# A change to a kernel

A Trainium2 kernel in Tile. Each change is traced through the code before it is run; then its result is given, and at the end why.

## The inputs

From the reference program:

~~~python
D_MODEL = 1024
BATCH = 1
SEQ = 1024
DEPTH = 2
CHUNK = 64
N_EVEN = (DEPTH + 1) // 2
N_ODD = DEPTH // 2
EPS = 1e-6
S5_WIDTH = D_MODEL
S5_GROUP = 16
S5_GROUPS = S5_WIDTH // S5_GROUP
S5_STATE = 64
RET_HEADS = 8
RET_DK = D_MODEL // (2 * RET_HEADS)
RET_DV = D_MODEL // RET_HEADS
RET_QK = RET_HEADS * RET_DK
RET_WIDTH = RET_HEADS * RET_DV
ROPE_BASE = 10000.0
AB_IN = 2 * S5_WIDTH + 2 * RET_QK + 2 * RET_WIDTH
AB_MIX = S5_WIDTH + RET_WIDTH
CONV_WIDTH = D_MODEL
CONV_K = 31
C_IN = 3 * CONV_WIDTH
kernel_name = 'hybrid_s5_retention_conformer_conv'
_drawn_inputs = setup_inputs
def setup_inputs(seed: int = 0) -> dict:
    key = jax.random.key(seed)
    ks = jax.random.split(key, 24)
    f32 = jnp.float32
    nrm = lambda k, shape, s: jax.random.normal(k, shape, f32) * s
    G, N, H = S5_GROUPS, S5_STATE, S5_GROUP
    a_re = -0.5 + nrm(ks[4], (N_EVEN, G, N), 0.01)
    a_im = math.pi * jnp.arange(N, dtype=f32)[None, None, :] + nrm(ks[5], (N_EVEN, G, N), 0.01)
    log_dt = jax.random.uniform(ks[6], (N_EVEN, G), f32, math.log(1e-3), math.log(1e-1))
    return {
        'x': nrm(ks[0], (BATCH, SEQ, D_MODEL), 1.0),
        'norm_g': 1.0 + nrm(ks[1], (DEPTH, D_MODEL), 0.01),
        'final_g': 1.0 + nrm(ks[2], (D_MODEL,), 0.01),
        'w_in_ab': nrm(ks[3], (N_EVEN, D_MODEL, AB_IN), D_MODEL ** -0.5),
        's5_a_re': a_re,
        's5_a_im': a_im,
        's5_log_dt': log_dt,
        's5_b_re': nrm(ks[7], (N_EVEN, G, N, H), (2.0 * H) ** -0.5),
        's5_b_im': nrm(ks[8], (N_EVEN, G, N, H), (2.0 * H) ** -0.5),
        's5_c_re': nrm(ks[9], (N_EVEN, G, H, N), (2.0 * N) ** -0.5),
        's5_c_im': nrm(ks[10], (N_EVEN, G, H, N), (2.0 * N) ** -0.5),
        's5_d': nrm(ks[11], (N_EVEN, S5_WIDTH), 1.0),
        's5_glu_w': nrm(ks[12], (N_EVEN, S5_WIDTH, S5_WIDTH), S5_WIDTH ** -0.5),
        's5_glu_b': nrm(ks[13], (N_EVEN, S5_WIDTH), 0.01),
        'w_out_ab': nrm(ks[14], (N_EVEN, AB_MIX, D_MODEL), AB_MIX ** -0.5),
        'w_in_c': nrm(ks[15], (N_ODD, D_MODEL, C_IN), D_MODEL ** -0.5),
        'conv_w': nrm(ks[16], (N_ODD, CONV_K, CONV_WIDTH), CONV_K ** -0.5),
        'conv_b': nrm(ks[17], (N_ODD, CONV_WIDTH), 0.01),
        'conv_ln_g': 1.0 + nrm(ks[18], (N_ODD, CONV_WIDTH), 0.01),
        'conv_ln_b': nrm(ks[19], (N_ODD, CONV_WIDTH), 0.01),
        'w_out_c': nrm(ks[20], (N_ODD, CONV_WIDTH, D_MODEL), CONV_WIDTH ** -0.5),
    }
def setup_inputs(seed=0):
    import zlib
    import numpy as np
    out = dict(_drawn_inputs(seed))
    spreads = {}
    factors = {'norm_g': 5.542,
     'final_g': 30.85,
     's5_a_re': 64.0,
     's5_a_im': 50.504,
     's5_log_dt': 51.168,
     's5_b_re': 64.0,
     's5_b_im': 64.0,
     's5_c_re': 64.0,
     's5_c_im': 64.0,
     's5_glu_b': 8.0,
     'conv_b': 8.0,
     'conv_ln_g': 49.534,
     'conv_ln_b': 47.93}
    for name, (base, spread) in spreads.items():
        noise = np.random.default_rng([zlib.crc32(name.encode()), seed]).standard_normal(out[name].shape)
        drawn = base * np.exp(spread * noise) if base else spread * noise
        out[name] = __import__('jax').numpy.asarray(drawn.astype(out[name].dtype))
    for name, factor in factors.items():
        out[name] = (out[name] * factor).astype(out[name].dtype)
    return out
~~~

## The kernel

This version passes the check below. Parts that the changes do not touch are left out, as marked.

~~~python
import math
from contextlib import ExitStack, nullcontext, contextmanager
from itertools import chain, islice
import numpy as np
import concourse.bass as bass
import concourse.tile as tile
from concourse import mybir
from concourse.masks import make_identity
F32 = mybir.dt.float32
F32R = mybir.dt.float32r
I32 = mybir.dt.int32
AF = mybir.ActivationFunctionType
ALU = mybir.AluOpType
PSUM = bass.MemoryType.PSUM
DRAM = bass.MemoryType.DRAM
P = 128
D = 1024
T = 1024
KB = 8
HALF = 512
NH = 8
EPS = 1e-6
# ... lines 23 to 29 stand in the diff
G0 = 3
TP = 6
FIRST, MID, LOWS = 8, 15, 9
Y_ORDER = tuple(range(8)), (0, 2, 4, 6, 5, 7, 1, 3)
AHEAD = (0, 1, 2)
P_ORDER = ([(1, nb) for nb in range(4)] + [(2, nb) for nb in range(4)] +
           [(i, nb) for i in (6, 7) for nb in range(4)] + [(4, nb) for nb in range(4)])
V_ORDER = (1, 2, 6, 7, 3, 4, 5)
V_NG0, V_NG1, V_FG, V_GLUB, V_CB, V_LNG, V_LNB = range(7)
class Halves:
    def __init__(self, tiles):
        self.tiles = [t[:].rearrange("p (k n) -> p k n", k=KB // 2) for t in tiles]
    def __getitem__(self, i):
        p, kb, n = i
        return self.tiles[kb // (KB // 2)][p, kb % (KB // 2), n]
class Trunk:
    TAPS = (8, 7)
    def __init__(self, ctx, tc, A, out, dbg=None):
        self.ctx, self.tc, self.nc, self.A, self.out = ctx, tc, tc.nc, A, out
        self.dbg = dbg or {}
    def pool(self, name, bufs=1, space=None, stack=None, side=None):
# ... lines 51 to 55 left out
        return (stack or self.ctx).enter_context(self.tc.tile_pool(name=name, bufs=bufs, **kw))
    def bank(self, name, aux=True):
        p = self.ps_aux if aux else self.ps_mm
        return p.tile([P, HALF], F32, name=name, tag="aux" if aux else "mm")
    def vec(self, which, kb):
        return self.vecs[:, which * KB + kb: which * KB + kb + 1]
    def plan(self):
        A = self.A
        seq = [(A["w_ab"][nb], f"u{nb}") for nb in range(8)]
        seq += [(A["w_ab"][nb], f"g{nb}") for nb in range(8, 24)]
        for p in range(4):
            seq += [(A["w_ab"][28 + p], f"k{p}"), (A["w_ab"][24 + p], f"q{p}")]
            if p == 0:
                seq += [(None, f"V{i}_{j}") for i in V_ORDER for j in range(2)]
        seq += [(A["w_glu"][nb], f"glu{nb}") for nb in range(8)]
        def wo(*names):
            return [(None, n) for n in names]
        def ab(h):
            return [q for nb in range(8) for q in ((A["w_c"][8 + nb], f"cb{nb}_{h}"),
# ... lines 75 to 77 left out
        seq += wo(*(f"p{i}_{nb}" for i, nb in P_ORDER)) + wo("p5_0", "p3_0") + ab(0)
        seq += wo(*(f"p{i}_{nb}" for nb in range(1, 4) for i in (5, 3)))
        seq += cg(0, range(G0)) + ab(1) + cg(0, range(G0, 8))
        seq += cg(1, range(G0))
        seq += [(A["w_out_c"][nb], f"woc{nb}_{h}") for h in range(2) for nb in range(8)]
        self.wseq, self.wissued, self.wgot = seq, {}, 0
        self.low_load, self.early_low = {}, None
        self.ws_d, self.vs_d, self.xt_d = {}, {}, {}
        self.wnames, self.lo_d = {n for _, n in seq}, {}
    def wnext(self, name, ahead=2):
        assert self.wseq[self.wgot][1] == name, (self.wseq[self.wgot][1], name)
        for i in range(self.wgot, min(self.wgot + ahead + 1, len(self.wseq))):
            if i not in self.wissued:
                self.wissued[i] = self.wload(*self.wseq[i])
        self.wgot += 1
        return self.wissued.pop(self.wgot - 1)
    def wload(self, src, name):
# ... lines 95 to 101 left out
        tiles = None
        with (self.at(190000) if name == "cg3_0" else
# ... lines 104 to 110 left out
    def wload_again(self, src, name, low):
        nc = self.nc
        wf = self.wp.tile([P, D], F32, name=f"wf_{name}", tag="wf", bufs=3)
        wh = self.wp.tile([P, KB, P], F32R, name=f"wh_{name}", tag="wh", bufs=3)
# ... lines 115 to 126 left out
        wl = self.wp.tile([P, KB, P], F32R, name=f"wl_{name}", tag="wl", bufs=3)
# ... lines 128 to 130 left out
    def wload_f32(self, src, name):
        wf = self.wp.tile([P, D], F32, name=f"wf_{name}", tag="wf", bufs=3)
        self.nc.sync.dma_start(wf[:], src if len(src.shape) == 2 else src.rearrange("p k n -> p (k n)"))
        return wf
    def wload_split(self, wf, name, e):
        wh = self.wp.tile([P, KB, P], F32R, name=f"wh_{name}", tag="wh", bufs=3)
        wl = self.wp.tile([P, KB, P], F32R, name=f"wl_{name}", tag="wl", bufs=3)
# ... lines 138 to 142 left out
        i, nb = int(name[1]), int(name[3])
# ... lines 144 to 149 left out
    def value_sums(self, pool, k):
# ... lines 151 to 155 left out
        a11, s3, s2, s4 = (t[:] for t in a)
        for i in (7, 6, 3, 5):
            if (i, j) not in self.vs_d:
                self.vs_d[i, j] = self.dram.tile([P, D], F32, name=f"vs{i}_{j}")
        e.tensor_tensor(s3, a11, s3, op=ALU.subtract)
        e.tensor_tensor(s2, s2, s3, op=ALU.subtract)
        e.tensor_tensor(s4, s4, s2, op=ALU.subtract)
        e.tensor_tensor(a11, a11, s2, op=ALU.add)
        for i, t in ((7, s3), (6, s2), (3, s4), (5, a11)):
            self.nc.sync.dma_start(self.vs_d[i, j][:, c], t)
    def input_sums(self, pool, kb):
        nc, a = self.nc, []
        for q, tag in enumerate(("wa", "wb", "wc", "wd")):
            a.append(pool.tile([P, HALF], F32, name=f"xa{q}_{kb}", tag=tag, bufs=2))
            nc.sync.dma_start(a[q][:], self.A["xT"][kb + 4 * (q // 2), :, q % 2 * HALF:(q % 2 + 1) * HALF])
        return kb, [t[:] for t in a]
    def input_sums_made(self, kb, a):
        nc, v = self.nc, self.nc.vector
        x11, x12, x21, x22 = a
        g1, g2 = self.vec(V_NG0, kb), self.vec(V_NG0, kb + 4)
        nc.scalar.mul(x11, x11, g1)
        nc.scalar.mul(x12, x12, g1)
        v.tensor_tensor(x11, x12, x11, op=ALU.subtract)
        v.scalar_tensor_tensor(x12, x22, g2, x12, op0=ALU.mult, op1=ALU.subtract)
        v.scalar_tensor_tensor(x22, x22, g2, x11, op0=ALU.mult, op1=ALU.subtract)
        v.scalar_tensor_tensor(x21, x21, g2, x22, op0=ALU.mult, op1=ALU.subtract)
        for i, t in ((2, x22), (3, x12), (4, x21), (1, x11)):
            if i not in self.xt_d:
                self.xt_d[i] = self.dram.tile([4, P, HALF], F32, name=f"xt{i}")
            nc.sync.dma_start(self.xt_d[i][kb], t)
    def weight_low(self, pool, k, tags, bufs, e=None, cast=None):
        bufs = bufs if type(bufs) is tuple else (bufs, bufs)
        nm, nb, h = ("cb", "ca")[k % 2], k // 4, k // 2 % 2
        key, c = f"{nm}{nb}", slice(h * HALF, (h + 1) * HALF)
        src = self.A["w_c"][nb + 8 * (nm == "cb")].rearrange("p k n -> p (k n)")
        f = pool.tile([P, HALF], F32, name=f"lf_{k}", tag=tags[k % 2][0], bufs=bufs[0])
        hi = pool.tile([P, HALF], F32R, name=f"lh_{k}", tag=tags[k % 2][1], bufs=bufs[1])
        self.nc.sync.dma_start(f[:], src[:, c])
        (self.nc.gpsimd.tensor_copy if cast else self.nc.scalar.copy)(hi[:], f[:])
        (e or self.nc.vector).tensor_tensor(hi[:], f[:], hi[:].bitcast(F32), op=ALU.subtract)
        if key not in self.lo_d:
            self.lo_d[key] = self.dram.tile([P, D], F32, name=f"lo_{key}")
        self.nc.sync.dma_start(self.lo_d[key][:, c], hi[:].bitcast(F32))
    def weight_sums(self, pool, k):
        nb, c = k // 2, slice(k % 2 * HALF, (k % 2 + 1) * HALF)
# ... lines 201 to 204 left out
        a11, s3, s2, s4 = (t[:] for t in a)
        for i in (7, 6, 3, 5):
            if (i, nb) not in self.ws_d:
                self.ws_d[i, nb] = self.dram.tile([P, D], F32, name=f"ws{i}_{nb}")
        v.tensor_tensor(s3, a11, s3, op=ALU.subtract)
        v.tensor_tensor(s2, s2, s3, op=ALU.subtract)
        v.tensor_tensor(s4, s4, s2, op=ALU.subtract)
        v.tensor_tensor(a11, a11, s2, op=ALU.add)
        for i, t in ((7, s3), (6, s2), (3, s4), (5, a11)):
            self.nc.sync.dma_start(self.ws_d[i, nb][:, c], t)
    def wload_pieces(self, src, name, pieces, lo):
        nc = self.nc
        wf = self.wp.tile([P, D], F32, name=f"wf_{name}", tag="wf", bufs=3)
        wh = self.wp.tile([P, KB, P], F32R, name=f"wh_{name}", tag="wh", bufs=3)
        wl = self.wp.tile([P, KB, P], F32R, name=f"wl_{name}", tag="wl", bufs=3)
        yield wh, wl
        fl = "p k n -> p (k n)"
        for i in range(pieces):
            c = slice(i * D // pieces, (i + 1) * D // pieces)
            nc.sync.dma_start(wf[:, c], src.rearrange(fl)[:, c])
            h = wh[:].rearrange(fl)[:, c]
            nc.scalar.copy(h, wf[:, c])
            lo[i].tensor_tensor(wl[:].rearrange(fl)[:, c], wf[:, c], h.bitcast(F32), op=ALU.subtract)
            yield
    def mm3(self, ps, w, kb, x, start, stop):
        nc = self.nc
        wh, wl = w
        xh, xl = x
# ... lines 233 to 250 stand in the diff
    def run(self):
        tc, nc, A = self.tc, self.nc, self.A
        self.ps_mm = self.pool("ps_mm", 3, PSUM)
        self.cp = self.pool("cp")
        self.wp = self.pool("wp")
        self.opA = self.pool("opA", 16)
        self.dram = self.pool("dram", 1, DRAM)
# ... lines 258 to 266 left out
        nc.scalar.copy(self.warm[:], self.ones[:, 0:1])
# ... lines 268 to 271 left out
        self.gs_d = dt("gs_d", [D, T])
        self.gr_d = dt("gr_d", [D, T])
        self.yn_d = dt("yn_d", [D, T])
        self.yr_d = dt("yr_d", [D, T])
        self.x1_d = dt("x1_d", [D, T])
        self.ux_d = dt("ux_d", [D, HALF])
        with ExitStack() as mid:
            self.mid = self.pool("mid", 1, stack=mid)
            self.ps_aux = self.pool("ps_aux", 5, PSUM, stack=mid)
# ... lines 281 to 286 left out
    def layer0_front(self, st):
        tc, nc, A = self.tc, self.nc, self.A
        sp = self.pool("s5c", 1, stack=st)
        uv = self.pool("uv", 1, stack=st)
        early = ExitStack()
        ev = self.pool("ev", 1, stack=early)
        xs = [[None] * KB for _ in range(2)]
# ... lines 294 to 313 stand in the diff
                    nc.scalar.activation(acc[h][:], xt[kb][h], AF.Square)
                return
            sq = ev.tile([P, T], F32, name=f"sq_{kb}", tag="sq", bufs=2)
            nc.scalar.activation(sq[:], xt[kb][:], AF.Square)
            for h in range(2):
                c = slice(h * HALF, (h + 1) * HALF)
                nc.vector.tensor_tensor(ssum[:, c] if kb == KB - 1 else acc[h][:], acc[h][:], sq[:, c], op=ALU.add)
        idle = self.bank("idle")
        for _ in range(WARM):
            nc.tensor.matmul(idle[:, :P], self.ones[:], self.ones[:], start=True, stop=True)
        acc = [self.bank(f"ss{h}") for h in range(2)]
        def x_split(kb, h, t, g):
            xh = self.op_tile(self.opA, f"A{h}", f"xh_{kb}_{h}")
            xl = self.op_tile(self.opA, f"A{h}", f"xl_{kb}_{h}")
            cast = nc.scalar.mul(xh[:], t, g)
            split = nc.vector.scalar_tensor_tensor(xl[:], t, g, xh[:].bitcast(F32), op0=ALU.mult, op1=ALU.subtract)
# ... lines 330 to 369 stand in the diff
        rps = acc[1]
        self.token_sums([(rps, ssum[:])])
        r_mm = [self.first_stat, self.last_stat]
        self.rsqrt(self.Rtok[:], rps[:].rearrange("p (b x) -> p b x", x=64)[:, :, 0], 1.0 / D)
        for h in range(2):
            rp = acc[h]
            self.spread(rp[:], self.Rtok[:, 4 * h:4 * h + 4])
            nc.scalar.copy(self.R[:, h * HALF:(h + 1) * HALF], rp[:])
            r_mm += [self.first_spread, self.last_spread]
# ... lines 379 to 390 stand in the diff
            ut = uv.tile([P, 8, P], F32, name=f"ut_{nb}", tag="ut", bufs=2)
            def evac(h, ps):
                r = self.R[:, h * HALF:(h + 1) * HALF]
                self.u_evac[nb] = nc.vector.tensor_tensor(
                    ut[:, ::-1, h * 64:(h + 1) * 64], ps[:].rearrange("p (m j) -> p j m", j=8),
# ... lines 396 to 402 stand in the diff
        def gate_block(nb, w, dst):
            gt = uv.tile([P, T], F32, name=f"gt_{nb}", tag="ut", bufs=2)
            def evac(h, ps):
                c = slice(h * HALF, (h + 1) * HALF)
                self.gate_evac = nc.vector.tensor_tensor(gt[:, c], ps[:], self.R[:, c], op=ALU.mult)
                nc.scalar.activation(gt[:, c], gt[:, c], AF.Silu)
            scaled(nb, w, f"g{nb}", evac)
            k = nb % 8
            nc.sync.dma_start(dst[k * P:(k + 1) * P], gt[:])
        for nb in range(3):
            u_block(nb)
        with self.tc.issue_after(xdma.ins), self.tc.issue_after(r_done.ins):
            zero = ev.tile([P, P], F32, name="zero")
# ... lines 416 to 418 left out
            self.s5_params(sp, ev)
# ... lines 420 to 422 left out
        sums = self.pool("sums", 1, stack=st)
        self.s5 = self.pool("s5w", 1, stack=st)
        for nb in range(5, 8):
# ... lines 426 to 428 left out
        for nb in range(8, 24):
# ... lines 430 to 435 left out
            gate_block(nb, self.wnext(f"g{nb}"), self.gs_d if nb < 16 else self.gr_d)
# ... lines 437 to 444 left out
            with self.tc.issue_after(self.gate_evac.ins):
                if nb in (9, 11):
                    odd = self.input_sums(sums, nb - 9)
                elif nb in (10, 12):
                    self.input_sums_made(*self.input_sums(sums, nb - 9))
                elif 13 <= nb < 21:
                    self.weight_sums(sums, nb - 13)
        w, self.k0 = self.wnext("k0"), [self.bank(f"mm_k0_{h}", aux=False) for h in range(2)]
        for h in range(2):
            self.gemm(self.k0[h][:], w, xs[h])
        self.s5_out(7)
    def square_sum(self, pool, t, nb, h, key, accs):
        nc = self.nc
        tag = "sacc" if nb == 0 else "cs" if (key, nb, h) == ("s1", KB - 1, 0) else "ev"
        sq = pool.tile([P, HALF], F32, name=f"{key}q{nb}_{h}", tag=tag, bufs=4 if tag == "ev" else 1)
        nc.scalar.activation(sq[:], t[:], AF.Square)
        if nb == 0:
            accs[(key, h)] = [sq[:]]
        elif nb < KB - 1:
            a = accs[(key, h)][0]
            nc.gpsimd.tensor_tensor(a, a, sq[:], op=ALU.add)
        else:
            accs[(key, h)].append(sq[:])
# ... lines 468 to 474 left out
    def at(self, priority):
# ... lines 476 to 482 left out
    def token_sums(self, terms):
        terms = [(ps[:, b * 64:(b + 1) * 64], a[:, b * P:(b + 1) * P]) for ps, a in terms
                 for b in range(a.shape[1] // P)]
        for i, (o, a) in enumerate(terms):
            self.last_stat = self.nc.tensor.matmul(o, a, self.ones[:, :64], start=i == 0, stop=i == len(terms) - 1)
            if i == 0:
                self.first_stat = self.last_stat
# ... lines 490 to 495 left out
        nb = r4.shape[1]
# ... lines 497 to 501 left out
    def rstd(self, parts, pool, name, idle=0, banks=None):
        nc = self.nc
        n = parts[0].shape[1]
        nb = n // P
        bank = (lambda nm: banks.tile([P, HALF], F32, name=nm, tag="cn")) if banks else self.bank
        ps = bank(f"{name}_ps")
        self.token_sums([(ps, a) for a in parts])
        if idle:
            wait = self.bank(f"{name}_wait", aux=False)
# ... lines 511 to 519 left out
    def s5_params(self, sp, tp):
        nc, A = self.nc, self.A
        v = nc.vector
        n_ = [0]
        NP = 32
# ... lines 525 to 530 left out
        def ts(o, a, s1, op0, s2=None, op1=None):
# ... lines 532 to 543 left out
        are, aim, ldt = prm[:, 0, :], prm[:, 1, :], prm[:, 2, :]
# ... lines 545 to 572 left out
        live = t()
# ... lines 574 to 600 left out
        sq = t((2, NP))
# ... lines 602 to 622 left out
        def cmul(orr, oi, ar, ai, brr, bii, shape, eng=v):
            t1, t2, t3, t4 = t(shape), t(shape), t(shape), t(shape)
# ... lines 625 to 689 left out
        x2 = [tp.tile([P, 2, NP, 16], F32, name=f"s5bb{i}", tag="sq", bufs=2) for i in range(2)]
# ... lines 691 to 729 left out
    def s5_states(self, B):
# ... lines 731 to 744 left out
        V = []
# ... lines 746 to 800 left out
        ps = [self.bank(f"y{g2}_{B}") for g2 in range(2)]
# ... lines 802 to 825 left out
    def retention(self, st):
        nc, A = self.nc, self.A
# ... lines 828 to 846 left out
        for pair in range(4):
            if pair == 0:
                with ExitStack() as vst:
                    V = self.ret_values(self.pool("vp", 1, stack=vst))
# ... lines 851 to 864 left out
            ahead = pair in AHEAD and self.ret_proj(pair + 1)
# ... lines 866 to 871 left out
        nc, A, rp = self.nc, self.A, self.r0
# ... lines 873 to 907 left out
    def ret_values(self, vp):
# ... lines 909 to 929 left out
        spare = [tuple(vp.tile([P, HALF], F32R, name=f"xt{q}{kb}") for q in "hl") for kb in range(4)]
        xs = {1: self.xs[0][:4], 2: self.xs[0][4:], 3: self.xs[1][4:], 6: fetch(2, x12), 7: fetch(3, spare)}
        for n, i in enumerate(V_ORDER):
# ... lines 933 to 936 left out
            for j in range(2):
                wh, wl = (t[:].rearrange("p (k a) n -> p k (a n)", a=4) for t in self.wnext(f"V{i}_{j}"))
# ... lines 939 to 1057 left out
            on = rp.tile([P, 4, P], F32, name=f"on_{h}_{hf}", tag="on", bufs=3)
# ... lines 1059 to 1082 left out
    def split(self, src, hi, lo, eng, behind=None):
# ... lines 1084 to 1086 left out
    def layer0_back_and_layer1(self, st):
        nc, A = self.nc, self.A
# ... lines 1089 to 1091 left out
        self.ps_aux = self.pool("ps_aux1", 1, PSUM, stack=st)
# ... lines 1093 to 1095 left out
        def load_split(src, name, halves):
            res = [{}, {}]
            def put(kb, h, f):
                a, b = (self.op_tile(self.opA, f"A{h}", f"{name}{q}{kb}_{h}") for q in "hl")
# ... lines 1100 to 1106 left out
            for h in range(2):
                for n, kb in enumerate(Y_ORDER[h]):
# ... lines 1109 to 1111 left out
                    else:
                        if n % 2 == 0:
                            f2 = self.wp.tile([P, 2, HALF], F32, name=f"{name}f{kb}_{h}", tag="wf", bufs=3)
# ... lines 1115 to 1127 left out
        for nb, h in [(0, 0), (1, 0), (0, 1), (1, 1)] + [(nb, h) for nb in range(2, 6) for h in range(2)] + [(6, 0), (7, 0), (6, 1), (7, 1)]:
# ... lines 1129 to 1132 left out
            yn = lp.tile([P, HALF], F32, name=f"yn{nb}_{h}", tag="ev", bufs=4)
# ... lines 1134 to 1162 left out
            glu_end = v.scalar_tensor_tensor(t2f[nb][:], sg0.pop(nb)[:], 0.5, t3f[nb][:], op0=ALU.mult, op1=ALU.add)
        def operand(name, tag, f):
            a, b = (self.op_tile(opB if tag[0] == "B" else self.opA, tag, f"{name}{q}") for q in "hl")
# ... lines 1166 to 1170 left out
        def less(name, kb, h, tag):
            f = yr_load(f"{name}f" if h else f"{name}g", kb, h)
            v.tensor_tensor(f[:], f[:], t2f[kb][:], op=ALU.subtract)
# ... lines 1174 to 1178 left out
        def x_load(src, name, tag="ld"):
            xt = lp.tile([P, HALF], F32, name=name, tag=tag, bufs=2)
            nc.sync.dma_start(xt[:], src)
            return xt
        hx = [None, None]
        accs, kept = {}, {}
        def x1_done(i, nb, h, ps, xt, x0=None):
            t = lp.tile([P, HALF], F32, name=f"x1_{nb}_{h}", **({"tag": "xs", "bufs": 2} if i == KB - 1 else
                                                                {"tag": "ev", "bufs": 4}))
            if i == KB - 1:
                kept[h] = nb, t
            self.evac = v.tensor_tensor(t[:], ps[:], xt[:], op=ALU.add)
# ... lines 1191 to 1193 left out
            self.square_sum(lp, t, i, h, "s1", accs)
        def x_tile(nb, h, tag="ld"):
            return x_load(A["xT"][nb, :, hs(h)], f"xr{nb}_{h}", tag)
        SIDE = ("cs", "pilot", "cq", "sq")
        def side(name, nb):
            return lp.tile([P, HALF], F32, name=f"{name}{nb}", tag=SIDE[nb], bufs=1)
        def w_out_first():
            nc.scalar.activation(self.warm[:], self.ones[:, 0:1], AF.Sqrt)
            m1, u2, u3, yr0, t2, t3, t4 = {}, {}, {}, None, None, None, None
            for i, nb in P_ORDER:
                w = self.wnext(f"p{i}_{nb}")
# ... lines 1205 to 1208 left out
                if (i, nb) == (2, 1):
                    t3 = behind(self.evac, lambda kb: operand(f"t3{kb}", "B0", t3f[kb][:]))
                if (i, nb) == (6, 0):
                    t4 = behind(self.evac, lambda kb: less("yr0", kb, 0, "A0"))
                ps = self.bank(f"mm_w{i}{nb}", aux=False)
                self.gemm(ps[:], w, {1: ys0, 2: yr0, 6: t2, 7: t3, 4: t4}[i])
                if i == 1:
                    m1[nb] = side("m1", nb)
                    m1_copy = nc.scalar.copy(m1[nb][:], ps[:])
                elif i == 2:
                    x1_done(nb, nb, 0, ps, m1[nb], x_tile(nb, 0))
                elif i == 6:
                    t = u2[nb] = lp.tile([P, HALF], F32, name=f"u2_{nb}", tag="u", bufs=5)
                    self.evac = v.tensor_tensor(t[:], ps[:], m1.pop(nb)[:], op=ALU.add)
                elif i == 7:
                    t, t2x = lp.tile([P, HALF], F32, name=f"u3_{nb}", tag="u", bufs=5), u2.pop(nb)
                    self.evac = v.tensor_tensor(t[:], ps[:], t2x[:], op=ALU.add)
                    u3[nb] = side("u3x", nb)
                    gp.tensor_tensor(u3[nb][:], t[:], x_tile(nb + 4, 0, "xs")[:], op=ALU.add)
                    with self.at(100500):
                        for z, r in ((t2x, nb), (t, nb + 4)):
                            gp.tensor_tensor(z[:], z[:], x_tile(r, 1)[:], op=ALU.add)
                            nc.sync.dma_start(self.ux_d[rows(r)], z[:])
                else:
                    x1_done(nb + 4, nb + 4, 0, ps, u3.pop(nb))
                if (1, 1) <= (i, nb) <= (6, 0):
                    with self.tc.issue_after(m1_copy.ins):
                        lows(1)
                if (i, nb) == (6, 3):
# ... lines 1238 to 1247 stand in the diff
            w = self.wnext(f"p3_{nb}")
            ps = self.bank(f"mm_w3{nb}", aux=False)
            self.gemm(ps[:], w, self.yr1, hold3)
            x1_done(2 * nb + 1, nb, 1, ps, t)
        def h1(h):
            rp = self.rstd(accs[("s1", h)], lp, f"r1_{h}")
            res = []
            for kb in range(KB):
# ... lines 1256 to 1258 left out
                n = t if h else ps_cv.tile([P, HALF], F32, name=f"xn{kb}_{h}", tag="cv")
# ... lines 1260 to 1264 left out
                a, b = (self.op_tile(self.opA, f"A{h}", f"h1{q}{kb}_{h}") for q in "hl")
                g = self.vec(V_NG1, kb)
                nc.scalar.mul(a[:], n[:], g)
                v.scalar_tensor_tensor(b[:], n[:], g, a[:].bitcast(F32), op0=ALU.mult, op1=ALU.subtract)
# ... lines 1269 to 1273 left out
        def ab(h):
            for nb in range(8):
                wb = self.wnext(f"cb{nb}_{h}")
                pb = self.bank(f"mm_b{nb}_{h}", aux=False)
                with self.tc.issue_after(self.last_mm.ins) if nb == 1 else nullcontext():
                    self.gemm(pb[:], wb, hx[h])
                sg = lp.tile([P, HALF], F32, name=f"sb{nb}_{h}", tag="ev", bufs=4)
                nc.scalar.activation(sg[:], pb[:], AF.Tanh, scale=0.5)
                wa = self.wnext(f"ca{nb}_{h}")
                pa = self.bank(f"mm_a{nb}_{h}", aux=False)
                self.gemm(pa[:], wa, hx[h])
# ... lines 1285 to 1287 left out
                else:
                    nc.scalar.copy(u[:, :PADW], tail[:, nb, :])
                v.scalar_tensor_tensor(u[:, PADW:], sg[:], 1.0, pa[:], op0=ALU.add, op1=ALU.mult)
                if h == 0:
                    nc.scalar.copy(tail[:, nb, :], u[:, HALF:])
                ub[h][nb] = u
        def gates(halves, nbs, hold={}):
            for nb in nbs:
                wg = self.wnext(f"cg{nb}_{halves[0]}")
                for h in halves:
                    pg = self.bank(f"mm_g{nb}_{h}", aux=False)
                    self.gemm(pg[:], wg, hx[h], hold.get(nb) if len(halves) == 1 else None)
                    sg = lp.tile([P, HALF], F32, name=f"sgg{nb}_{h}", tag="ev", bufs=4)
# ... lines 1301 to 1306 left out
        cv = [[None] * 8 for _ in range(2)]
# ... lines 1308 to 1310 left out
        def conv(h, n2):
            accs_, outs, us, s0s = [], [], [], []
            late = h == 0 and n2 == 0
            for nb in (n2, n2 + 1):
                u = ub[h][nb]
                with self.at(105000 + 100000 * h + 100 * nb):
                    s0 = lp.tile([P, HALF], F32, name=f"tp{nb}_{h}_0", tag="tp", bufs=TP)
                    nc.scalar.activation(s0[:], u[:, 0:HALF], AF.Identity, scale=cw[:, nb, 0:1],
                                         bias=self.vec(V_CB, nb))
# ... lines 1320 to 1325 left out
                acc = ps_cv.tile([P, HALF], F32, name=f"cv{nb}_{h}", tag="cv")
                if not late:
                    with self.at(105000 + 100000 * h + 100 * nb):
                        nc.scalar.copy(acc[:], s0[:])
                accs_.append(acc)
                outs.append(opB.tile([P, HALF], F32, name=f"co{nb}_{h}", tag="B0"))
            for k in range(NT[h], CONV_K):
                for i, nb in enumerate((n2, n2 + 1)):
# ... lines 1334 to 1337 left out
                    if k == CONV_K - 1 and n2 >= 4:
                        v.tensor_tensor(accs_[i][:], accs_[i][:], pilot[h][:], op=ALU.subtract)
# ... lines 1340 to 1343 left out
            cv[h][n2:n2 + 2] = outs
        def conv_pilot(h):
            sm = lp.tile([P, HALF], F32, name=f"cs_{h}", tag="cs", bufs=1)
            gp.tensor_tensor(sm[:], cv[h][0][:], cv[h][1][:], op=ALU.add)
            gp.tensor_tensor(sm[:], sm[:], cv[h][2][:], op=ALU.add)
            sr = lp.tile([P, HALF], F32R, name=f"csr_{h}", tag="pilot", bufs=1)
            gp.tensor_tensor(sr[:], sm[:], cv[h][3][:], op=ALU.add)
# ... lines 1351 to 1355 left out
        def csquare(h, nb):
            sq = (self.opA.tile([P, HALF], F32, name=f"cvq{nb}_{h}", tag="A1") if h else
                  lp.tile([P, HALF], F32, name=f"cvq{nb}_{h}", tag="sq", bufs=1))
            nc.scalar.activation(sq[:], cv[h][nb][:], AF.Square)
            return sq
        def conv_center(h):
            acc = lp.tile([P, HALF], F32, name=f"cq_{h}", tag="cq", bufs=1)
            for nb in range(4):
                c = cv[h][nb]
                gp.tensor_tensor(c[:], c[:], pilot[h][:], op=ALU.subtract)
                if nb == 0:
                    nc.scalar.activation(acc[:], c[:], AF.Square)
                else:
                    gp.tensor_tensor(acc[:], acc[:], csquare(h, nb)[:], op=ALU.add)
            sm = lp.tile([P, HALF], F32, name=f"cs2_{h}", tag="cs", bufs=1)
            accs[("cv", h)] = sm, acc
        def conv_sums(h, n2):
            sm, acc = accs[("cv", h)]
            for nb in (n2, n2 + 1):
                if nb == 5:
                    gp.tensor_tensor(sm[:], cv[h][4][:], cv[h][5][:], op=ALU.add)
                elif nb == 6:
                    gp.tensor_tensor(sm[:], sm[:], cv[h][6][:], op=ALU.add)
                if nb < 7:
                    gp.tensor_tensor(acc[:], acc[:], csquare(h, nb)[:], op=ALU.add)
        def conv_norm(h):
            sm, acc = accs[("cv", h)]
            st = ps_cv.tile([P, HALF], F32, name=f"cst_{h}", tag="cn")
            q7 = csquare(h, 7)
            s1, s2 = st[:, 0:256], st[:, 256:512]
            if h == 0:
                gp.tensor_tensor(sm[:], sm[:], cv[h][7][:], op=ALU.add)
# ... lines 1388 to 1394 stand in the diff
            nc.scalar.activation(q4, st4[:, 0, :, 0], AF.Square, scale=1.0 / D)
            nc.scalar.mul(d4, st4[:, 0, :, 0], 1.0 / D)
            v.scalar_tensor_tensor(v4, st4[:, 1, :, 0], 1.0 / D, q4, op0=ALU.mult, op1=ALU.subtract)
            self.rsqrt(r4, v4)
            v.tensor_tensor(d4, d4, r4, op=ALU.mult)
            Rp = ps_cv.tile([P, HALF], F32, name=f"cR_{h}", tag="cn")
            self.spread(Rp[:], r4)
            Dp = ps_cv.tile([P, HALF], F32, name=f"cD_{h}", tag="cn")
            self.spread(Dp[:], d4)
            self.norm_mm[h] = self.last_stat, self.last_spread
            R = lp.tile([P, HALF], F32, name=f"RL_{h}", tag="cq", bufs=1)
            dl = lp.tile([P, HALF], F32, name=f"dl_{h}", tag="cs", bufs=1)
            for nb in range(8):
                c = cv[h][nb]
                e1, e = (v, gp) if h == 0 else (gp, gp) if nb in (3, 5, 7) else (v, v)
                z = ps_cv.tile([P, HALF], F32, name=f"zz{nb}_{h}", tag="cv") if e is v else c
                e1.tensor_tensor(z[:], c[:], (R if e1 is gp else Rp)[:], op=ALU.mult)
                if nb == 0:
                    nc.scalar.copy(R[:], Rp[:])
                    nc.scalar.copy(dl[:], Dp[:])
                e.tensor_tensor(z[:], z[:], dl[:], op=ALU.subtract)
                nc.scalar.activation(z[:], z[:], AF.Silu, scale=self.vec(V_LNG, nb), bias=self.vec(V_LNB, nb))
# ... lines 1417 to 1422 left out
                a, b = (self.op_tile(*pt, f"z{q}{nb}_{h}") for q in "hl")
# ... lines 1424 to 1427 left out
        def w_out_c(h, nb, cols, hold=None):
            w = self.wnext(f"woc{nb}_{h}")
            tag, bufs = ("tp", TP) if h and nb > 4 else ("ld", 2)
            xt = lp.tile([P, HALF], F32, name=f"x1l{nb}_{h}", tag=tag, bufs=bufs)
            with self.tc.issue_after(self.early_low.ins) if h and nb > 4 else nullcontext():
                nc.sync.dma_start(xt[:], self.x1_d[rows(nb), hs(h)])
            t = self.opA.tile([P, HALF], F32, name=f"x2_{nb}_{h}", tag=f"A{h}")
            sq = lp.tile([P, HALF], F32, name=f"s2q{nb}_{h}", tag="sacc" if nb == 0 else "ev",
                         bufs=1 if nb == 0 else 4)
            final[h].append((t, sq))
            def part(c):
                ps = self.bank(f"mm_oc{nb}_{h}_{c.start}", aux=False)
                n = c.stop - c.start
                self.gemm(ps[:, :n], w, [(a[:, c], b[:, c]) for a, b in zs[h]], hold)
                self.last_add = v.tensor_tensor(t[:, c], ps[:, :n], xt[:, c], op=ALU.add)
                nc.scalar.activation(sq[:, c], t[:, c], AF.Square)
                if 0 < nb < KB - (h == 1):
                    a = final[h][0][1]
                    gp.tensor_tensor(a[:, c], a[:, c], sq[:, c], op=ALU.add)
                nc.scalar.mul(t[:, c], t[:, c], self.vec(V_FG, nb))
            for c in cols:
                yield part(c)
        def final_norm(h, c):
# ... lines 1451 to 1455 left out
            for nb in range(8):
                if nb == 4:
                    yield
                if nb == 1 and not end:
                    nc.scalar.copy(R[:, :n], rp[:, :n])
# ... lines 1461 to 1463 left out
                if n == HALF:
                    e.tensor_tensor(t[:], t[:], (R if e is gp else rp)[:], op=ALU.mult)
                    nc.sync.dma_start(self.out[rows(nb), c0:c0 + n], t[:])
                    continue
                if nb % 2 == 0:
                    o = lp.tile([P, 2, n], F32, name=f"fo{nb}_{c0}", tag="u", bufs=5)
                e.tensor_tensor(o[:, nb % 2, :], t[:, c], (R if e is gp else rp)[:, :n], op=ALU.mult)
                if nb % 2:
                    nc.sync.dma_start(self.out[(nb - 1) * P:(nb + 1) * P, c0:c0 + n]
                                      .rearrange("(b p) t -> p b t", b=2), o[:])
        with self.at(100000):
# ... lines 1475 to 1481 stand in the diff
                w_out_rest(nb)
            h1(1)
        with self.at(300000):
            gates((0,), range(G0), {0: {5: self.last_stat}, 1: {0: self.last_stat, 3: self.last_spread}, 2: {0: self.last_spread}})
            with self.at(210000):
                ab(1)
            gates((0, 1), range(G0, 8))
            gates((1,), range(G0))
        for h in range(2):
            for n2 in range(0, 8, 2):
                if n2 == 4:
                    with self.at(150000 + h):
                        conv_pilot(h)
                with self.at(800000 + 10000 * h + 1000 * n2):
                    conv(h, n2)
                with self.at(199000 if h == 0 else 160000):
# ... lines 1498 to 1501 left out
            with self.at(199000 if h == 0 else 160000):
                conv_norm(h)
            full, quarters = [slice(0, HALF)], [slice(0, 256), slice(256, HALF)]
            def blocks(h, nbs, hold={}):
                for nb in nbs:
                    for _ in w_out_c(h, nb, full, hold.get(nb)):
                        pass
            with self.at(400000):
                if h == 0:
                    blocks(0, range(N0))
                    continue
                stat, spread = self.norm_mm[1]
                blocks(0, range(N0, 8), {N0: {HOLD: stat}, N0 + 1: {0: spread}})
            with self.at(410000):
                blocks(1, range(3))
                with self.tc.issue_after(self.last_mm.ins):
# ... lines 1518 to 1520 left out
            with self.at(430000):
# ... lines 1522 to 1525 left out
                with self.at(420000):
                    first = final_norm(1, quarters[0])
                    next(first)
                sums, spread = self.last_stat, self.last_spread
# ... lines 1530 to 1533 left out
                with self.at(425000), self.tc.issue_after(self.last_add.ins):
# ... lines 1535 to 1538 left out
def _blocks(w):
    n = w.shape[1] // P
    return np.ascontiguousarray(w.reshape(KB, P, n, P).transpose(2, 1, 0, 3))
def _shape_constants():
    f = np.float32
    c = {}
    half = 32
    freqs = (f(10000.0) ** (-np.arange(half, dtype=f) / f(half))).astype(f)
    ang = (np.arange(T, dtype=f)[None, :] * freqs[:, None]).astype(f).astype(np.float64)
    cos, sin = np.cos(ang), np.sin(ang)
    rope = np.stack([np.concatenate([cos, cos] * 2, 0), np.concatenate([sin, -sin] * 2, 0)], 1)
    c["rope_k"] = rope.astype(f)
    gam = 1.0 - 2.0 ** (-5.0 - np.arange(NH, dtype=np.float64))
    i = np.arange(P, dtype=np.float64) % 64
    c["ret_eps"] = (EPS / (0.125 * gam[None, :] ** (i + 1.0)[:, None]) ** 2).astype(f)
    jj, ii = np.meshgrid(i, i[:64], indexing="ij")
    gh = gam.reshape(4, 2).T.repeat(64, axis=0)
    c["ret_mask"] = (gh[:, :, None] ** (np.abs(ii - jj) - (ii + 1.0))[:, None, :]).astype(f)
    c["ret_kdec"] = (gam[None, :] ** (63.0 - i)[:, None]).astype(f)
    c["ret_g64"] = np.repeat((gam ** 64.0).reshape(4, 2).T, 64, axis=0).astype(f)
    m01 = np.ones((P, P), f)
    m01[:, 0] = 0.0
    c["s5_m01"] = m01
    return {k: np.ascontiguousarray(v) for k, v in c.items()}
def layout(inp):
    inp = {k: np.asarray(v) for k, v in inp.items()}
    f = np.float32
    A = {}
    A["xT"] = inp["x"][0].T.reshape(KB, P, T)
    w = inp["w_in_ab"][0]
    s5p = np.arange(D).reshape(8, 8, 16).transpose(0, 2, 1).reshape(D)
# ... lines 1570 to 1578 stand in the diff
    wo = inp["w_out_ab"][0]
    A["w_out"] = np.concatenate([_blocks(wo[:1024][s5p]), _blocks(wo[1024:])], 0)
    A["w_c"] = _blocks(inp["w_in_c"][0])
    A["w_out_c"] = _blocks(inp["w_out_c"][0])
    col = lambda v: v.reshape(KB, P).T
# ... lines 1584 to 1590 stand in the diff
    A["s5_prm"] = np.stack([gn(inp["s5_a_re"][0]), gn(inp["s5_a_im"][0]), gn(ldt)], axis=1)
    b = lambda a: a.reshape(32, 2, 64, 16).transpose(1, 2, 0, 3).reshape(P, 32, 16)
    c = lambda a: b(a.transpose(0, 2, 1))
    A["s5_br"], A["s5_bi"] = b(inp["s5_b_re"][0]), b(inp["s5_b_im"][0])
    A["s5_cr"], A["s5_ci"] = c(inp["s5_c_re"][0]), c(inp["s5_c_im"][0])
    for k in ("r", "i"):
        cc = A["s5_c" + k].reshape(2, 64, 32, 16)
        z = np.zeros((2, 64, 32, 2, 16), f)
        for g in range(2):
            z[g, :, :, g, :] = cc[g]
        A["s5_cb" + k] = z.reshape(P, 32, 32)
    dd = np.zeros((8, 8, 16, 16), f)
    dk = inp["s5_d"][0].reshape(8, 8, 16)
    for h in range(16):
        dd[:, :, h, h] = dk[:, :, h]
    A["s5_dd"] = dd.reshape(8, P, 16).transpose(1, 0, 2)
    A.update(_shape_constants())
    return {k: np.ascontiguousarray(v, dtype=f) for k, v in A.items()}
def body(tc, A, out, dbg=None):
    with ExitStack() as ctx:
        Trunk(ctx, tc, A, out, dbg).run()
def kernel(**inputs):
# ... lines 1613 to 1616 left out
    A = {k: nc.dram_tensor(k, v.shape, F32, kind="ExternalInput").ap() for k, v in arrays.items()}
    out = nc.dram_tensor("outT", (D, T), F32, kind="ExternalOutput").ap()
# ... lines 1619 to 1621 left out
    return np.ascontiguousarray(r.results[0]["outT"].T)[None]
~~~

## The check

Each version is built for the chip and then run in the instruction-level simulator with its race detector on. The run must end, and the outputs must be finite and agree with the reference within bounds. A version can fail by a data race, a semaphore race, a deadlock, NaN or inf, wrong values, a read of memory that it has not written, or a refusal by the build. The simulator fills memory that was never written with NaN and refuses most reads of bytes that still belong to an earlier tile. Tile gives a tile its slot at its first write; tiles of one tag take their slots in the order in which the code first writes them, while other ready work may be reordered; a deadlock over slots is found when the kernel is built.

## Change 1, to the kernel above

~~~diff
--- before.py
+++ after.py
@@ -23,7 +23,7 @@
 CONV_K = 31
 MAGIC = 12582912.0
 N0, HOLD = 5, 1
-WARM = 10
+WARM = 9
 IDLE = 3
 TWICE = ("wo", "cb", "ca", "cg")
 LO_V = {f"g{i}" for i in range(1, 10)} | {"u4", "u5", "u6"}
@@ -233,18 +233,18 @@
         nc.tensor.matmul(ps, wh[:, kb, :], xh, start=start, stop=False)
         nc.tensor.matmul(ps, wh[:, kb, :], xl, start=False, stop=False)
         self.last_mm = nc.tensor.matmul(ps, wl[:, kb, :], xh, start=False, stop=stop)
-    def gemm(self, ps, w, xs, hold=None):
+    def gemm(self, ps, w, xs, hold=None, ahead={}):
         seq = [(w, xs, kb) for kb in range(KB)]
-        self.gemm_seq(ps, seq, hold)
+        self.gemm_seq(ps, seq, hold, ahead)
     def after_pass(self, ins):
         if ins is not None:
             self.chained([ins], self.last_mm)
-    def gemm_seq(self, ps, seq, hold=None, ahead={}):
+    def gemm_seq(self, ps, seq, hold=None, ahead={}, begin=True):
         with ExitStack() as held:
             for i, (w, xs, kb) in enumerate(seq):
                 if hold and i in hold:
                     held.enter_context(self.tc.issue_after(hold[i].ins))
-                self.mm3(ps, w, kb, (xs[kb][0][:], xs[kb][1][:]), i == 0, i == len(seq) - 1)
+                self.mm3(ps, w, kb, (xs[kb][0][:], xs[kb][1][:]), begin and i == 0, i == len(seq) - 1)
                 self.after_pass(ahead.get(i))
     def op_tile(self, pool, tag, name):
         return pool.tile([P, HALF], F32R, name=name, tag=tag)
@@ -294,20 +294,24 @@
         self.plan()
         ssum = ev.tile([P, T], F32, name="ssum")
         self.vecs = self.cp.tile([P, 7 * KB], F32, name="vecs")
-        xv = ev.tile([P, 7 * KB + T], F32, name="xv")
-        xt = {}
-        wf = [ev.tile([P, T], F32, name=f"wf01_{i}", tag="sq", bufs=2) for i in range(2)]
-        w01 = [[self.wp.tile([P, KB, P], F32R, name=f"w{q}_u{nb}", tag=f"w{q}", bufs=3) for q in "hl"] for nb in range(2)]
-        def weights_in(a, b):
-            c = slice(a % 4 * 2 * P, (a % 4 * 2 + (b - a) * 2) * P)
-            nc.sync.dma_start(wf[a // 4][:, c], A["w01"][a // 4, :, c])
-        def weights_split(a, b):
-            for nb in range(2):
-                o = (a % 4 * 2 + nb * (b - a)) * P
-                f = wf[a // 4][:, o:o + (b - a) * P].rearrange("p (k n) -> p k n", n=P)
-                wh, wl = w01[nb]
-                nc.scalar.copy(wh[:, a:b, :], f)
-                nc.vector.tensor_tensor(wl[:, a:b, :], f, wh[:, a:b, :].bitcast(F32), op=ALU.subtract)
+        xv = ev.tile([P, 7 * KB + HALF], F32, name="xv")
+        x0b = ev.tile([P, HALF], F32, name="x0b")
+        xt = {0: (xv[:, 7 * KB:], x0b[:])}
+        JOIN = 2
+        wj = [ev.tile([P, JOIN, 3, P], F32R, name=f"w{q}_j") for q in "hl"]
+        wu = [[self.wp.tile([P, KB, P], F32R, name=f"w{q}_u{nb}", tag=f"w{q}", bufs=3) for q in "hl"] for nb in range(3)]
+        f0, f1 = (ev.tile([P, T], F32, name=f"wf01_{i}", tag="sq", bufs=2) for i in range(2))
+        f2, f3 = (self.wp.tile([P, D], F32, name=f"wf_u{i}", tag="wf", bufs=3) for i in range(2))
+        def weights_in(f, at, a, b):
+            nc.sync.dma_start(f[:, at:at + b - a], A["w012"][:, a:b])
+        def weights_split(f, hi, lo, e=nc.vector):
+            nc.scalar.copy(hi, f)
+            e.tensor_tensor(lo, f, hi.bitcast(F32), op=ALU.subtract)
+        def joint(kb):
+            weights_split(f0[:, kb * 3 * P:(kb + 1) * 3 * P].rearrange("p (b n) -> p b n", n=P),
+                          *(w[:, kb] for w in wj))
+        def single(f, nb, a, b, e=nc.vector):
+            weights_split(f.rearrange("p (k n) -> p k n", n=P), *(w[:, a:b, :] for w in wu[nb]), e)
         def squares(kb):
             if kb == 0:
                 for h in range(2):
@@ -330,40 +334,49 @@
             xs[h][kb] = (xh, xl)
             return cast, split
         nc.sync.dma_start(xv[:], A["x0v"])
-        weights_in(0, 2)
-        xt[0] = xv[:, 7 * KB:7 * KB + HALF], xv[:, 7 * KB + HALF:]
+        weights_in(f0, 0, 0, 3 * P)
+        nc.sync.dma_start(x0b[:], A["xT"][0][:, HALF:])
+        weights_in(f0, 3 * P, 3 * P, 6 * P)
         x_split(0, 0, xt[0][0], xv[:, V_NG0 * KB:V_NG0 * KB + 1])
+        joint(0)
         nc.vector.tensor_copy(self.vecs[:], xv[:, :7 * KB])
-        weights_split(0, 2)
+        x_split(0, 1, xt[0][1], self.vec(V_NG0, 0))
+        joint(1)
         for kb in range(1, KB):
             t = xt[kb] = ev.tile([P, T], F32, name=f"x_{kb}", tag="xin", bufs=7)
             xdma = nc.sync.dma_start(t[:], A["xT"][kb])
             if kb == 1:
-                weights_in(2, 4)
-            if kb == 3:
-                weights_in(4, 8)
-        x_split(0, 1, xt[0][1], self.vec(V_NG0, 0))
+                weights_in(f1, 0, 6 * P, 10 * P)
+            elif kb == 3:
+                weights_in(f2, 0, 10 * P, 18 * P)
+            elif kb == 5:
+                weights_in(f3, 0, 18 * P, 24 * P)
         for kb in range(1, KB):
             for h in range(2):
                 cast, split = x_split(kb, h, xt[kb][:, h * HALF:(h + 1) * HALF], self.vec(V_NG0, kb))
             if kb == 1:
-                weights_split(2, 4)
-            if kb == 3:
-                weights_split(4, 8)
+                for nb in range(2):
+                    single(f1[:, nb * 2 * P:(nb + 1) * 2 * P], nb, 2, 4)
+            elif kb == 3:
+                for nb in range(2):
+                    single(f2[:, nb * 4 * P:(nb + 1) * 4 * P], nb, 4, 8)
+        single(f3[:, :6 * P], 2, 2, 8, nc.gpsimd)
         with self.tc.issue_after(split.ins), self.tc.issue_after(cast.ins):
             for kb in range(KB):
                 squares(kb)
         self.xs = xs
+        for nb in range(3):
+            self.wissued[nb] = wu[nb]
         for nb in range(2):
-            self.wissued[nb] = w01[nb]
-        w2 = [self.wnext(f"u{nb}", ahead=1) for nb in range(2)]
-        u01 = [[self.bank(f"mm_u{nb}_{h}", aux=nb == 1 or h == 1) for h in range(2)] for nb in range(2)]
-        order = [(q, nb, 0, 0) for q in range(3) for nb in range(2)] + [
-            (q, nb, h, kb) for kb in range(KB) for h in range(2) for nb in range(2) for q in range(3) if h or kb]
+            self.wnext(f"u{nb}", ahead=0)
+        u012 = [[self.bank(f"mm_u{nb}_{h}", aux=nb == 1 or h == 1) for h in range(2)] for nb in range(3)]
+        order = [(q, nb, 0, 0) for q in range(3) for nb in range(3)] + [
+            (q, nb, h, kb) for kb in range(KB) for h in range(2) for nb in range(3 if kb < JOIN else 2)
+            for q in range(3) if h or kb]
         for n, (q, nb, h, kb) in enumerate(order):
-            w, x = w2[nb][q == 2], xs[h][kb][q == 1]
+            w = wj[q == 2][:, kb, nb] if kb < JOIN else wu[nb][q == 2][:, kb]
             with self.tc.issue_after(self.last_mm.ins) if n else nullcontext():
-                self.last_mm = nc.tensor.matmul(u01[nb][h][:], w[:, kb, :], x[:], start=kb == 0 and q == 0,
+                self.last_mm = nc.tensor.matmul(u012[nb][h][:], w, xs[h][kb][q == 1][:], start=kb == 0 and q == 0,
                                                 stop=kb == KB - 1 and q == 2)
         self.R = self.mid.tile([P, T], F32, name="R0")
         self.Rtok = self.mid.tile([P, 8], F32, name="Rtok")
@@ -379,12 +392,15 @@
         r_done = self.last_inverse
         def scaled(nb, w, name, cb):
             for h in range(2):
+                if nb == 2:
+                    ps, rest = u012[2][h], [(w, xs[h], kb) for kb in range(JOIN, KB)]
+                    if h:
+                        self.after_pass(r_mm[0])
+                    self.gemm_seq(ps[:], rest, *([{0: r_mm[1], 4: r_mm[5]}, {3: r_mm[2]}] if h else []), begin=False)
+                    cb(h, ps)
+                    continue
                 ps = self.bank(f"mm_{name}_{h}", aux=False)
-                if nb == 2 and h:
-                    self.after_pass(r_mm[0])
-                    self.gemm_seq(ps[:], [(w, xs[h], kb) for kb in range(KB)], {0: r_mm[1], 4: r_mm[5]}, {3: r_mm[2]})
-                else:
-                    self.gemm(ps[:], w, xs[h])
+                self.gemm(ps[:], w, xs[h])
                 cb(h, ps)
         self.u_evac = {}
         def u_block(nb):
@@ -396,7 +412,7 @@
                     r.rearrange("p (m j) -> p j m", j=8), op=ALU.mult)
             if nb < 2:
                 for h in range(2):
-                    evac(h, u01[nb][h])
+                    evac(h, u012[nb][h])
             else:
                 scaled(nb, self.wnext(f"u{nb}"), f"u{nb}", evac)
             nc.sync.dma_start(self.u_d[nb].rearrange("j h g m -> (h g) j m"), ut[:])
@@ -1238,10 +1254,10 @@
                     self.t1 = behind(self.evac, lambda kb: less("yr1", kb, 1, "A1"))
                 if (i, nb) == (7, 3):
                     self.yr1 = behind(self.evac, lambda kb: operand(f"yr1{kb}", "B1", yr_load("yr1g", kb, 1)[:]))
-        def w_out_rest(nb, hold=None, hold3=None):
+        def w_out_rest(nb, hold=None, hold3=None, ahead={}):
             w = self.wnext(f"p5_{nb}")
             ps = self.bank(f"mm_w5{nb}", aux=False)
-            self.gemm(ps[:], w, self.t1, hold)
+            self.gemm(ps[:], w, self.t1, hold, ahead)
             x1_done(2 * nb, nb + 4, 1, ps, x_load(self.ux_d[rows(nb + 4)], f"uxl{nb + 4}"))
             t = lp.tile([P, HALF], F32, name=f"u4_{nb}", tag="dg", bufs=1)
             v.tensor_tensor(t[:], ps[:], x_load(self.ux_d[rows(nb)], f"uxl{nb}")[:], op=ALU.add)
@@ -1388,7 +1404,7 @@
                 gp.tensor_tensor(acc[:], acc[:], q7[:], op=ALU.add)
                 self.token_sums([(s1, sm[:]), (s2, acc[:])])
             else:
-                self.token_sums([(s1, sm[:]), (s2, acc[:]), (s1, cv[h][7][:]), (s2, q7[:])])
+                self.token_sums([(s1, sm[:]), (s1, cv[h][7][:]), (s2, acc[:]), (s2, q7[:])])
             st4 = st[:].rearrange("p (k b x) -> p k b x", k=2, x=64)
             t4 = [lp.tile([P, 4], F32, name=f"cn4_{i}_{h}", tag=f"cn4_{i}", bufs=1) for i in range(4)]
             d4, q4, v4, r4 = (t[:] for t in t4)
@@ -1475,7 +1491,7 @@
             w_out_first()
             h1(0)
         with self.at(200000):
-            w_out_rest(0, {4: self.last_stat, 6: self.last_spread}, {0: self.last_spread})
+            w_out_rest(0, {4: self.last_stat, 6: self.last_spread}, {0: self.last_spread}, {3: self.first_stat})
             with self.at(110000):
                 ab(0)
             for nb in range(1, 4):
@@ -1570,9 +1586,9 @@
     order = np.concatenate([w[:, 0:1024][:, s5p], w[:, 1024:2048][:, s5p], w[:, 4096:5120], w[:, 2048:3072]],
                            axis=1)
     A["w_ab"] = _blocks(order)
-    w01 = A["w_ab"][:2].transpose(1, 0, 2, 3)
-    part = lambda a, b: w01[:, :, a:b].reshape(P, -1)
-    A["w01"] = np.stack([np.concatenate([part(0, 2), part(2, 4)], 1), part(4, 8)])
+    part = lambda b, c, d, e: A["w_ab"][b:c, :, d:e].transpose(1, 0, 2, 3).reshape(P, -1)
+    A["w012"] = np.concatenate([part(0, 3, 0, 1), part(0, 3, 1, 2), part(0, 2, 2, 4), part(0, 2, 4, 8),
+                                part(2, 3, 2, 8)], axis=1)
     wv = w[:, 3072:4096].reshape(4, 2, P, 2, HALF)
     A["w_v"] = wv.transpose(3, 0, 2, 1, 4).reshape(8, P, KB, P)
     A["w_glu"] = _blocks(inp["s5_glu_w"][0][s5p][:, s5p])
@@ -1584,7 +1600,7 @@
     A["vecs"] = np.concatenate([col(inp["norm_g"][0]), col(inp["norm_g"][1]), col(inp["final_g"]),
                                 col(inp["s5_glu_b"][0][s5p]), col(inp["conv_b"][0]), col(inp["conv_ln_g"][0]),
                                 col(inp["conv_ln_b"][0])], axis=1)
-    A["x0v"] = np.concatenate([A.pop("vecs"), A["xT"][0]], 1)
+    A["x0v"] = np.concatenate([A.pop("vecs"), A["xT"][0][:, :HALF]], 1)
     A["conv_w"] = inp["conv_w"][0].reshape(CONV_K, KB, P).transpose(2, 1, 0)
     gn = lambda a: a.reshape(32, 2, 64).transpose(1, 2, 0).reshape(P, 32)
     ldt = np.broadcast_to(inp["s5_log_dt"][0][:, None], (64, 64))
~~~

### Trace

1. The diff, hunk by hunk.
   - `WARM` goes from 10 to 9: one fewer warm-up matmul into the `idle` bank.
   - `gemm` gains `ahead` and `gemm_seq` gains `begin`; these affect issue edges and the start flag.
   - The front inputs change: `xv` shrinks by HALF, `x0b` is new, `wj` holds joint weights for kb 0 and 1, `wu` holds three blocks, and f0 to f3 are staging tiles (tags `sq` and `wf`).
   - The load and split loops are rewritten against `A["w012"]`.
   - The first matmul run grows from u0 and u1 to u0, u1 and u2: `u012`, six PSUM banks in place of four.
   - `scaled` finishes u2 in its existing banks over kb 2 to 7.
   - `evac` uses `u012`; `w_out_rest` gains `ahead`; `token_sums` for the h=1 conv norm has its terms reordered.
   - In `layout`, `w012` replaces `w01` and `x0v` is narrower.

2. `WARM`: `range(9)` still writes `idle[:, :P]` with start and stop both true, and nothing printed reads `idle`. Closed.

3. Layout of `w012`. The widths in units of P are 3, 3, 4, 8 and 6, so the boundaries fall at 3, 6, 10, 18 and 24. The loads take 0..3 and 3..6 into f0, 6..10 into f1, 10..18 into f2 and 18..24 into f3. The largest is 8P = 1024 columns, which fits T and D. `part(0, 2, 2, 4)` is ordered p, block, k, n, and `single(f1[:, nb*2P:(nb+1)*2P], nb, 2, 4)` reads block nb first. The indices agree.

4. Does any matmul read weights never written? `wu[nb]` for nb 0 and 1 receives kb 2..3 and 4..7; `wu[2]` receives 2..7; kb 0 and 1 of all three live in `wj`. The order loop picks `wj` for `kb < JOIN` and `scaled` starts u2 at `range(JOIN, KB)`. The unwritten kb 0 and 1 of `wu` are never read. `single(f3..., nc.gpsimd)` has only SBUF operands, which the engine can reach.

5. Input x0: `xv` is 56 + 512 wide, and so is `x0v`. `x0b` is loaded from `A["xT"][0][:, HALF:]`. `x_split(0, 1, ...)` uses `self.vec`, and the `tensor_copy` to `self.vecs` stands before it. Closed.

6. The weight stream: `wissued` is preset for 0, 1 and 2; `wnext("u0", ahead=0)` and u1 pop two, and `u_block(2)` later calls `wnext("u2")`, which finds index 2 and prefetches u3 and u4. Their `wh` slots free after the u0 and u1 matmuls. No name mismatch.

7. Accumulation in u2: the first write has `start=kb == 0 and q == 0`, later ones not; the rest runs with `begin=False`, so no second clear, and stop falls at its last pass. Six passes make indices 0..5, so the hold keys 0 and 4 and the ahead key 3 all exist.

8. PSUM slots. `ps_mm` has 3 and `ps_aux` has 5, eight banks in all. The rule is `aux=nb == 1 or h == 1`. For three blocks: u0_0 and u2_0 go to `mm`; u0_1, u1_0, u1_1 and u2_1 go to `aux`. The `aux` tag also carries `idle`, `ss0` and `ss1`. That is seven tiles on five slots. Before the change it was six, and the sixth could take the slot of `idle`. Does the seventh get one?

9. First writes in code order under tag `aux`: `idle` (warm-up), `ss0` and `ss1` (the Square activations at kb 0, written in the code before the matmul run), then u1_0 from the opening group at h=0, kb=0, then u0_1, u1_1 and u2_1 at h=1, kb=0. Slots: `idle`, `ss0`, `ss1`, u1_0, u0_1 fill five. u1_1 takes the slot of `idle`. u2_1 needs the release of one of `ss0`, `ss1`, u1_0, u0_1, u1_1.

10. When can each be released?
   - u0_1, u1_0 and u1_1 are last read in `evac`, which multiplies by `self.R`.
   - `ss1` is `rps = acc[1]`, then `rp = acc[1]` for h=1; `ss0` is `rp = acc[0]` for h=0. Both end with `nc.scalar.copy(self.R[...], rp[:])`.

   So every candidate waits for at least part of R. R comes from `self.rsqrt` over `rps`, which comes from `token_sums`, whose first matmul is `r_mm[0]`, that is `first_stat`.

11. Can `first_stat` run while u2_1 waits? By data alone it could, since `rps` and `ssum` do not touch u2_1. But `scaled` at nb=2, h=1 calls `self.after_pass(r_mm[0])`, that is `self.chained([ins], self.last_mm)`. At that point `last_mm` is the final matmul of u2_0, at kb=7. The body of `chained` is left out. Its use fixes the direction: `ahead={3: first}` is paired with `hold={4: last}`, so the given instruction comes behind the named pass and the next pass behind it. Thus `first_stat` waits for u2_0's last matmul.

12. Does u2_0's last matmul depend on u2_1's first write? The order loop wraps each matmul in `issue_after(self.last_mm.ins)`, a strict chain on the tensor queue. The second part iterates kb outermost, then h, then nb. At kb=0 it emits h=1 for nb 0, 1, 2, so the first write of u2_1 is (q=0, nb=2, h=1, kb=0). Next is kb=1, h=0, which includes (nb=2, h=0, kb=1), a write to u2_0. That write lies behind the first write of u2_1 in the chain. The rest of u2_0, kb 2..7, accumulates into the same bank and follows it.

13. The loop is closed: u2_1's first write waits for a slot; the slot waits for R; R waits for `first_stat`; `first_stat` waits for u2_0's kb=7 matmul; that waits for u2_0's kb=1 matmul; and that waits, through the chain, for u2_1's first write. Would another reordering help? Tag order is fixed by the code, and both the chain and the `after_pass` edge are explicit, so none would. The third `mm` slot does not help, since u2_1 is tagged `aux`.

14. Was the earlier version free of this cycle? There u2_1 was `aux=False`, taken from `ps_mm` after u0_0 and u2_0, which fits three slots. The six `aux` tiles needed only the release of `idle`. So the cycle is new.

15. The remaining places. `token_sums` with order s1, s1, s2, s2 starts only at i == 0 and ends at the last term. The PSUM page of the Trainium skill says a first matmul clears the bits of its bank, and that later ones overwrite clear columns and add to set ones, so the sums stand. In `w_out_rest`, `ahead={3: self.first_stat}` puts the statistic after pass 3, while `hold` at 4 and 6 follows; the evaluation at call time takes the h1(0) statistics, and no edge runs backwards. Closed.

16. Weighing: the data, index and flag changes hold. The bank count does not: six `aux` tiles must live together on five slots, and the issue edges stop any of them from being released first. The cycle holds on every schedule, provided `chained` orders as its uses show. The forecast is a deadlock over slots, found at the build.

Verdict before the run: it deadlocks (chance of passing: 4 in 100).

### Result

The version deadlocked.

~~~text
DeadlockException: Deadlock detected!
Tile wf_u6_790 (needed by I-793, InstDMACopy from kernel.py::224) is waiting for a slot of tag 'wf' of pool 'wp' (bufs=3); all of that tag's slots are held by wf_u3_409, wf_u4_415, wf_u5_730.
Tile wh_u3_410 (needed by I-413, InstTensorCopy from kernel.py::226) is waiting for a slot of tag 'wh' of pool 'wp' (bufs=3); all of that tag's slots are held by wh_u0_112, wh_u1_114, wh_u2_116.
Tile mm_u2_1_269 (needed by I-285, InstMatmult from kernel.py::379) is waiting for a slot of tag 'aux' of pool 'ps_aux' (bufs=5); all of that tag's slots are held by mm_u0_1_265, mm_u1_0_266, mm_u1_1_267, ss0_132, ss1_133.
If the tiles on a line above must be live at the same time, raise bufs= for their tag or give some of them another tag.
  line 1635, in kernel: with tile.TileContext(nc, schedule_with_timeline_sim=True) as tc:
~~~

## Trying a fix

Step 13 found this loop: `mm_u2_1_269` (I-285, line 379) waits on `aux`, `bufs=5`, held by the three `mm_u` tiles, `ss0_132` and `ss1_133`. The `wh_u3_410` and `wf_u6_790` waits follow from the stalled matmuls. The repair must put u2_1 on the third `mm` slot.

~~~diff
--- before.py
+++ after.py
@@ -370,5 +370,5 @@
         for nb in range(2):
             self.wnext(f"u{nb}", ahead=0)
-        u012 = [[self.bank(f"mm_u{nb}_{h}", aux=nb == 1 or h == 1) for h in range(2)] for nb in range(3)]
+        u012 = [[self.bank(f"mm_u{nb}_{h}", aux=nb == 1 or (nb == 0 and h == 1)) for h in range(2)] for nb in range(3)]
         order = [(q, nb, 0, 0) for q in range(3) for nb in range(3)] + [
             (q, nb, h, kb) for kb in range(KB) for h in range(2) for nb in range(3 if kb < JOIN else 2)
~~~

Tag `mm` then carries u0_0, u2_0 and u2_1 on three slots. Tag `aux` carries six tiles, and the sixth needs only the release of `idle`. The statistics no longer stand behind a tile that waits for them. `mm_u3_0` waits for the evacuation of u0_0, which needs only R. Both pools keep their sizes. The remaining risk is a second slot or issue-edge fault, in the weight prefetch or `w_out_rest`, which the first one hid. Chance of passing: 87 in 100.

The patched version passed the check.

The pass confirms that with `mm_u2_1` on tag `mm` both tags fit their slots and no later deadlock, race or wrong value shows in the simulator; the patched version was not run on a chip. The patch cures the fault and keeps the joint run of three blocks. "The repair must put u2_1 on the third `mm` slot" is too strong: `mm_u1_1` could go there instead, leaving six `aux` tiles too.

## Why change 1 failed

The rule that decides the case is that a tile waits for a slot of its own tag, so a free slot of `mm` cannot serve a tile tagged `aux`. The message names tag and pool for each wait. Before the change `aux=nb == 1 or h == 1` met only two blocks, and u2_1 came from `scaled` with `aux=False`, so the statistics never stood behind a tile that needed their result.

On a chip. The build stops while the instructions are being ordered, so no program exists and nothing reaches a chip.

The trace in hindsight. Steps 8 to 13 decided it and hold: the count of tiles against slots, the one reuse of the slot of `idle`, and the loop through R and the tensor queue. The holders that steps 9 and 10 derive are those in the message.

Step 11 rested on the omitted body of `chained`, inferred from its use and declared as such. The deadlock fits that direction, but the message does not print the edge. Step 15's closings on `token_sums` and `ahead={3: self.first_stat}` agree with the pass of the patched version, which keeps both, though no run tested either alone.

To carry over. When more accumulators are opened together in PSUM, list the tiles of each tag in first-write order, and check whether the release of an older one depends on work queued behind the first write of the newest.
